# A change to a kernel

A Trainium2 kernel in raw Bass. Each change is traced through the code before it is run; then its result is given, and at the end why.

## The inputs

From the reference program:

~~~python
D_MODEL = 2048
BATCH = 1
SEQ = 256
DEPTH = 1
N_MEM = 256
MLA_HEADS = 16
QK_NOPE_DIM = 128
QK_ROPE_DIM = 64
V_HEAD_DIM = 128
KV_LORA_RANK = 512
QK_HEAD_DIM = QK_NOPE_DIM + QK_ROPE_DIM
SOFTMAX_SCALE = QK_HEAD_DIM ** -0.5
ROPE_THETA = 10000.0
Q_BLOCK = 128
LRU_WIDTH = D_MODEL
LRU_BLOCKS = 16
LRU_BLOCK_DIM = LRU_WIDTH // LRU_BLOCKS
LRU_CONV_WIDTH = 4
LRU_C = 8.0
X_HEADS = 4
X_HEAD_DIM = 128
D_FF = 5632
FFN_CONV_WIDTH = 3
EPS = 1e-6
Q_COLS = MLA_HEADS * QK_HEAD_DIM
IN_SIZES = (Q_COLS, KV_LORA_RANK, QK_ROPE_DIM, LRU_WIDTH, LRU_WIDTH, D_MODEL, D_MODEL)
IN_COLS = sum(IN_SIZES)
IN_SPLIT_IDX = tuple(int(v) for v in np.cumsum(IN_SIZES)[:-1])
kernel_name = "hybrid_mla_rglru_gated_merge_layer"
~~~

The reference program's inputs, by name, type and shape:

~~~text
x: float32 [1, 256, 2048]
mem: float32 [1, 256, 2048]
positions: int32 [1, 256]
g_pre_mix: float32 [1, 2048]
g_post_mix: float32 [1, 2048]
w_in: float32 [1, 2048, 11840]
g_ckv: float32 [1, 512]
w_ukv: float32 [1, 512, 4096]
w_o_mla: float32 [1, 2048, 2048]
w_conv_lru: float32 [1, 4, 2048]
b_conv_lru: float32 [1, 2048]
w_rg: float32 [1, 16, 128, 128]
b_rg: float32 [1, 16, 128]
w_ig: float32 [1, 16, 128, 128]
b_ig: float32 [1, 16, 128]
lru_lambda: float32 [1, 2048]
w_o_lru: float32 [1, 2048, 2048]
w_out: float32 [1, 2048, 2048]
g_pre_x: float32 [1, 2048]
g_post_x: float32 [1, 2048]
g_mem: float32 [1, 2048]
w_cq: float32 [1, 2048, 512]
w_ck: float32 [1, 2048, 512]
w_cv: float32 [1, 2048, 512]
w_co: float32 [1, 512, 2048]
g_pre_ffn: float32 [1, 2048]
g_post_ffn: float32 [1, 2048]
w_up: float32 [1, 2048, 11264]
w_fconv: float32 [1, 3, 11264]
b_fconv: float32 [1, 11264]
w_down: float32 [1, 5632, 2048]
~~~

## The kernel

This version passes the check below. Parts that the changes do not touch are left out, as marked.

~~~python
from contextlib import ExitStack
import concourse.bass as bass
from concourse import mybir
F32 = mybir.dt.float32
F32R = mybir.dt.float32r
I32 = mybir.dt.int32
ALU = mybir.AluOpType
ACT = mybir.ActivationFunctionType
AX = mybir.AxisListType.X
P = 128
D = 2048
T = 256
KT = D // P
HEADS, NOPE, ROPE = 16, 128, 64
QH = NOPE + ROPE
# ... lines 16 to 22 left out
SLOTS = 4
LEAD = 2
# ... lines 25 to 28 left out
OFF_GL = OFF_GM + D
# ... lines 30 to 43 left out
DN_HALF = [("plain", 1), ("plain", 3), ("first", 0), ("made", 0), ("first", 2), ("made", 2),
           ("plain", 5), ("first", 4), ("made", 4), ("first", 6), ("made", 6), ("plain", 7)]
DN_LAST = [[("plain", 1), ("plain", 3), ("first", 0), ("made", 0), ("first", 2), ("made", 2),
            ("first", 4), ("made", 4), ("plain", 5)],
           [("single", 0), ("single", 1), ("plain", 1), ("plain", 2), ("plain", 3), ("plain", 4), ("plain", 5)]]
DN_PLANS = [[(kind, pair, h) for h in range(2) for kind, pair in halves[h]] for halves in ([DN_HALF] * 2, [DN_HALF] * 2, DN_LAST)]
GL_PLAN = [[("plain", 0), ("plain", 2), ("plain", 4), ("first", 1), ("made", 1), ("first", 3),
# ... lines 51 to 56 stand in the diff
def dn_last_made(n, h):
    return [c for c in DN_MADE[n] if c in DN_ENTRIES[n][h]][-1]
NEG = -1e30
G_PRE_MIX, G_POST_MIX, G_PRE_X, G_POST_X, G_MEM, G_PRE_FFN, G_POST_FFN, B_CONV = range(0, 128, 16)
W_CONV, B_RG, B_IG, LAM, G_CKV = 128, 192, 208, 224, 240
W_F, B_F = 256, 640
# ... lines 63 to 76 stand in the diff
    def __init__(self, after, trips, ends, crosses=True, twice=()):
        self.trips, self.ends, self.n = trips, ends, len(ends)
        self.p0 = after.p_end if after else 0
        self.t0 = after.t_end if after else 0
        self.g0 = after.g_end if after else 0
        self.x0 = after.x_end if after else 0
        self.used, self.done, g = [], [], 0
        for e in ends:
            self.done += [g + j + 1 for j in range(e)]
            g += max(e, 1)
            self.used.append(g)
        self.steps, self.tiles = g, sum(ends)
        self.p_end = self.p0 + self.n * trips
        self.t_end = self.t0 + self.tiles * trips
        self.g_end = self.g0 + self.steps * trips
        self.x_end = self.x0 + (self.tiles * trips if crosses else 0)
        self.twice = (after.twice if after else []) + [self.p0 + c for c in twice]
        assert self.n % SLOTS == 0 and (not twice or trips == 1)
    def p(self, i, c):
        return i * self.n + self.p0 + c
    def t(self, i, j):
        return i * self.tiles + self.t0 + j
    def x(self, i, j):
        return i * self.tiles + self.x0 + j
    def g(self, i, off):
        return i * self.steps + self.g0 + off
    def landed(self, i, c):
        at = self.p0 + c
        more = sum(q <= at and q % SLOTS == at % SLOTS for q in self.twice)
        return i * (16 * self.n // SLOTS) + 16 * (at // SLOTS + 1 + more)
class Tally:
    def __init__(self, eng, sem):
        self.eng, self.sem, self.n, self.off = eng, sem, 0, 0
    def mark(self, ins):
        ins.then_inc(self.sem, 1)
        self.n += 1
        return ins
    def now(self):
        return self.off + self.n
    def wait(self):
        self.eng.wait_ge(self.sem, self.now())
    def link(self, ins):
        self.mark(ins)
        self.wait()
PH_A = Phase(None, 1, [0] * 7 + [1])
PH_Q0 = Phase(PH_A, 1, [0, 0, 0, 3])
PH_UKV = Phase(PH_Q0, 2, [4] * 4)
PH_Q = Phase(PH_UKV, HEADS // 2 - 1, [0, 0, 0, 3])
PH_GM = Phase(PH_Q, 2, [0, 0, 0, 2] * 2, crosses=False)
PH_OM = Phase(PH_GM, 2, [0, 0, 0, 2] * 2, crosses=False)
PH_LRU = Phase(PH_OM, 8, [0, 2, 0, 2])
PH_GL, PH_OL = [], []
# ... lines 129 to 135 stand in the diff
PH_CO = Phase(PH_CV, 1, [0] * 4)
PH_UP, PH_DN, _last = [], [], PH_CO
for _first, _count in GROUPS:
    PH_UP.append(Phase(_last, _count // 2, [0, 2, 0, 2]))
    _n = len(PH_DN)
    PH_DN.append(Phase(PH_UP[-1], 1, [0] * len(DN_PLANS[_n]), twice=DN_FIRST[_n]))
    _last = PH_DN[-1]
PIECES = _last.p_end
def build(nc, a, out):
    def w3(ap):
        return ap.rearrange("(k p) c -> p k c", p=P)
    w_in, w_ukv, w_om, w_ol, w_out = (w3(a[n][0]) for n in ("w_in", "w_ukv", "w_o_mla", "w_o_lru", "w_out"))
    w_ck, w_cv, w_cq, w_co = (w3(a[n][0]) for n in ("w_ck", "w_cv", "w_cq", "w_co"))
    w_up, w_dn = w3(a["w_up"][0]), w3(a["w_down"][0])
# ... lines 150 to 155 left out
    with ExitStack() as ctx:
        def sb(name, shape, dt=F32):
            return ctx.enter_context(nc.sbuf_tensor(name, shape, dt))
        def sem(name):
            return ctx.enter_context(nc.semaphore(name))
        raw = sb("raw", [P, SLOTS, 2048])
# ... lines 162 to 167 stand in the diff
        asp = sb("asp", [P, KT, 2 * T], F32R)
# ... lines 169 to 174 stand in the diff
        ones = sb("ones", [P, P])
        mask = sb("mask", [P, 3 * P])
        pos_i = sb("pos_i", [P, T + 1], I32)
        cur = sb("cur", [P, 512])
# ... lines 179 to 181 left out
        ps = ctx.enter_context(nc.psum_tensor("ps", [P, 8, 512], F32))
        g_x, big_b = cols_in[:, 0:KT], cols_in[:, KT:KT + KT * T].rearrange("p (k t) -> p k t", k=KT)
        def s(c, n=1):
            return scr[:, c * T:(c + n) * T]
        a_tok = big_a[:, :, :].rearrange("p (m k) t -> p m (k t)", m=2)
        b_tok = big_b[:, :, :].rearrange("p (m k) t -> p m (k t)", m=2)
# ... lines 188 to 193 stand in the diff
        LAST = [slice(D - 512 + h * T, D - 512 + (h + 1) * T) for h in range(2)]
        yg = scr[:, :].rearrange("p (m d) -> p m d", m=2)
        ckv_tok = scr[:, 0:4 * T].rearrange("p (m d) -> p m d", m=2)
        ckv_junk = [s(8, 2), s(10, 2)]
        ckv_diag, x_diag = ([cur[:, n * P:(n + 1) * P] for n in at] for at in ((0, 1), (2, 3)))
        X_ROW, invf = pos_i[:, 0:T].bitcast(F32), pos_i[:, T:T + 1].bitcast(F32)
        HT = [scr[:, n * 512:(n + 1) * 512].rearrange("p (k t) -> p k t", k=2) for n in range(2)]
# ... lines 201 to 212 left out
        H_FORM = s(4, 2)
# ... lines 214 to 216 left out
        g_res = scr[:, 4 * T:12 * T]
        junk, junk3 = ([scr[:, n * T:(n + 2) * T] for n in at] for at in ((0, 2), (12, 14)))
# ... lines 219 to 224 left out
        FORM = s(8, 2)
# ... lines 226 to 228 left out
        hi_done, lo_done, gemm_step = sem("hi_done"), sem("lo_done"), sem("gemm_step")
# ... lines 230 to 243 left out
        h_scaled, h_hi, h_lo = sem("h_scaled"), sem("h_hi"), sem("h_lo")
# ... lines 245 to 256 left out
        merged_out, m_turned, m_hi, m_lo = sem("merged_out"), sem("m_turned"), sem("m_hi"), sem("m_lo")
        mem_sq, mem_cols_in, mem_hi, mem_lo, mem_diag_made, mem_row_mm, mem_row_out = (
            sem(n) for n in ("mem_sq", "mem_cols_in", "mem_hi", "mem_lo", "mem_diag_made", "mem_row_mm", "mem_row_out"))
        rms_ready = sem("rms_ready")
        g_mix_in, wo_mm, wo_sq, wo_gain = (sem(n) for n in ("g_mix_in", "wo_mm", "wo_sq", "wo_gain"))
# ... lines 262 to 271 left out
        y_kept, fm_raw, fm_hi, fm_lo, sums_step, sums_made, q1_out, dn_out = (
            sem(n) for n in ("y_kept", "fm_raw", "fm_hi", "fm_lo", "sums_step", "sums_made", "q1_out", "dn_out"))
        h_form_raw, h_form_hi, h_form_lo, gl_q1, gl_done, gl_out, gl_gate, ol_done, ol_out = (
# ... lines 275 to 285 stand in the diff
            else:
                eng.wait_ge(co_mm, n + 1)
        def wo_cols(n):
            return n // 2 % 2, slice((n // 4) * 1024 + (n % 2) * 512, (n // 4) * 1024 + (n % 2 + 1) * 512)
        def quarter(b):
            return slice(b * 512, (b + 1) * 512)
        half = RANK + ROPE
        def dn_plain_bank(h, m, b):
            return 4 * h + 2 * m + b
        def free_step(ph, c):
            return ph.g(0, ph.used[c - SLOTS]) if c >= SLOTS else ph.g0
        def load_cols(eng, n):
            k, count = X_GROUPS[n]
            cols = slice(KT + k * T if n else 0, KT + (k + count) * T)
            eng.dma_start(cols_in[:, cols], a["x_cols"][:, cols]).then_inc(x_in[n], 16)
        def load_rows(eng, m):
            eng.dma_start(a_tok[:, m, :], x_tok[:, m, :]).then_inc(x_rows_in[m], 16)
        def load_half(eng, c, k):
            eng.dma_start(raw[:, c, k * half:(k + 1) * half], w_in[:, 2 * c + k, OFF_CKV:OFF_LX]).then_inc(
# ... lines 305 to 321 left out
        block = ctx.enter_context(nc.Block())
        def rounds(eng, ph, body, first_apart=False, last_apart=False):
# ... lines 324 to 334 left out
        def _(sp):
            def piece(ph, i, c, k, cols, src):
                if not isinstance(i, int) or ph.p(i, c) >= SLOTS:
                    sp.wait_ge(lo_done, ph.p(i, c) - SLOTS + 1)
                slot = (ph.p0 + c) % SLOTS
                dst = raw[:, slot, 0:k * cols].rearrange("p (k c) -> p k c", k=k)
                sp.dma_start(dst, src).then_inc(landed[slot], 16)
# ... lines 342 to 344 left out
            def plain(ph, w, base=0):
# ... lines 346 to 397 left out
            def first_blocks(ph, c, w, k, c0):
                slot = (ph.p0 + c) % SLOTS
                sp.wait_ge(lo_done, ph.p(0, c) - SLOTS + 1)
                sp.dma_start(raw[:, slot, 512:1024], w[:, k, c0 + 512:c0 + 1024]).then_inc(landed[slot], 16)
                sp.dma_start(raw[:, slot, 1024:2048], w[:, k + 1, c0:c0 + 1024]).then_inc(landed[slot], 16)
            def made_sums(ph, c, at):
                slot = (ph.p0 + c) % SLOTS
                sp.wait_ge(lo_done, ph.p(0, c) - SLOTS + 1)
                sp.wait_ge(sums_step, sums_ready(at))
                sp.dma_start(raw[:, slot, 0:1024], sums[at]).then_inc(landed[slot], 16)
            for h in range(2):
                for c, (kind, pair) in enumerate(GL_PLAN[h]):
                    c0, k = OFF_GL + 1024 * h, 2 * pair
                    if kind == "plain":
                        piece(PH_GL[h], 0, c, 2, 1024, w_in[:, k:k + 2, c0:c0 + 1024])
                    elif kind == "first":
                        first_blocks(PH_GL[h], c, w_in, k, c0)
                    else:
# ... lines 416 to 424 stand in the diff
            for c in range(4):
                piece(PH_CO, 0, c, 1, D, w_co[:, c:c + 1, :])
            for n, ((f0, fn), up, dn) in enumerate(zip(GROUPS, PH_UP, PH_DN)):
# ... lines 428 to 431 left out
                for c, (kind, pair, h) in enumerate(DN_PLANS[n]):
                    c0 = 1024 * h
# ... lines 434 to 445 left out
            def store(m, cols, count):
                sp.wait_ge(fin_out, count)
                sp.dma_start(out_tok[:, m, cols], out_sb[:, m, cols]).then_inc(out_stored, 16)
# ... lines 449 to 454 left out
        def _(pe):
# ... lines 456 to 466 left out
            def arrive(ph, i, c):
                pe.wait_ge(lo_done, ph.p(i, c) + 1)
# ... lines 469 to 533 left out
            def rows_mm(bank, src, k, m, c, cols, first, last):
                for t, (part, low) in enumerate(TERMS):
                    mm = pe.matmul(ps[:, bank, :], src[:, k, low * T + m * P:low * T + (m + 1) * P], wsp[:, c, part, cols],
                                   start=(first and t == 0), stop=(last and t == 2))
                return mm
# ... lines 539 to 602 left out
            def q_settled(ph, i, c):
# ... lines 604 to 606 left out
                for n, k, part in order:
                    j, w = Q_ORDER[n], T if part else 2 * T
                    last = (n, k, part) in ((0, 3, 0), (1, 3, 0), (2, 3, 1))
                    block = wsp[:, c % SLOTS, part, 0:8 * QH].rearrange("p (k c) -> p k c", k=4)[:, k, j * P:(j + 1) * P]
# ... lines 611 to 735 left out
            def turn_merged(ks):
                for k in ks:
                    if k % 4 == 0:
                        pe.wait_ge(merged_out, 2 * (k // 4) + 2)
                    if k >= 8 and k % 2 == 0:
                        pe.wait_ge(m_lo, k - 6)
                    turn(a_tok, k, 4 + k // 2 % 4, (k % 2) * T, m_turned)
            def form_mm(bank, lhs, slot, block, first, last):
                for t, (part, low) in enumerate(TERMS):
                    mm = pe.matmul(ps[:, bank, :], lhs(low), wsp[:, slot, part, quarter(block)],
                                   start=(first and t == 0), stop=(last and t == 2))
                return mm
            def gl_half(h):
                ph, (q1, q6, q7, q5) = PH_GL[h], range(4)
                def x_mm(c, k, m, b, first=False, last=False):
                    at = (k % 2) * 1024 + b * 512
                    return rows_mm(dn_plain_bank(1, m, b), hsp, k, m, c % SLOTS, slice(at, at + 512), first, last)
                def block(k, m):
                    return lambda low: hsp[:, k, low * T + m * P:low * T + (m + 1) * P]
                def form(pair, f):
                    return lambda low: h_forms[:, pair // 2, f, low, :]
                for c, (kind, pair) in enumerate(GL_PLAN[h]):
                    slot, k0, k1 = c % SLOTS, 2 * pair, 2 * pair + 1
# ... lines 759 to 792 left out
            def ol_half(h):
# ... lines 794 to 797 left out
                for c in range(8):
                    arrive(ph, 0, c)
                    ks = (2 * c, 2 * c + 1)
                    if c == 0 and h == 0:
                        pe.wait_ge(hrg_lo, KT)
                    if c == 0:
                        for n, freed in enumerate((1, 1, 2, 4)):
                            pe.wait_ge(gl_out, 8 * h + freed)
# ... lines 806 to 817 left out
                    mm.then_inc(gemm_step, 1)
                    if h == 1 and c == 3:
                        pe.wait_ge(gl_out, 16)
                        turn_merged(range(8))
# ... lines 822 to 850 stand in the diff
                        pe.wait_ge(x2_out, k // 2 + 2)
                    if k >= 8 and k % 2 == 0:
                        pe.wait_ge(x2_lo, k - 6)
# ... lines 854 to 860 stand in the diff
            for c in range(4):
                wide_piece(PH_CQ, 0, c, hsp, ready=lambda k: pe.wait_ge(x2_lo, k + 1))
            def x_scores(h):
# ... lines 864 to 947 left out
            for n, ((f0, fn), up, dn) in enumerate(zip(GROUPS, PH_UP, PH_DN)):
# ... lines 949 to 984 left out
                def dn_half(h):
                    q1, q6, q7, q5 = (4 * (1 - h) + b for b in range(4))
                    def x_mm(c, k, m, b, first=False, last=False):
                        at = (k % 2) * 1024 + b * 512
                        return rows_mm(dn_plain_bank(h, m, b), hsp, k, m, c % SLOTS, slice(at, at + 512), first, last)
                    def block(k, m):
                        return lambda low: hsp[:, k, low * T + m * P:low * T + (m + 1) * P]
                    def form(pair, f):
                        return lambda low: forms[:, pair // 2, f, low, :]
                    mine = DN_ENTRIES[n][h]
                    firsts, mades = ([c for c in mine if c in kept[n]] for kept in (DN_FIRST, DN_MADE))
                    for c in mine:
                        (kind, pair, _), slot = DN_PLANS[n][c], c % SLOTS
                        k0, k1 = 2 * pair, 2 * pair + 1
# ... lines 999 to 1051 left out
                def tiles(c):
                    kind, pair, _ = DN_PLANS[2][c]
# ... lines 1054 to 1078 left out
                for h in range(2):
                    for c in held:
                        for k in tiles(c):
                            mm = tail_mm(c, k, 1, 1, first=(h == 1 and k == tiles(held[0])[0]), last=(k == fn - 1),
                                         cols=h, bank=0 if h else 7)
# ... lines 1084 to 1090 left out
        def _(act):
# ... lines 1092 to 1094 left out
            def hi(ph, i, c):
                p0 = ph.p0 + c
                if isinstance(i, int) and ph.p(i, c) >= PIECES:
                    return
                if c >= SLOTS and c - SLOTS < ph.n:
                    act.wait_ge(gemm_step, ph.g(i, ph.used[c - SLOTS]))
                elif isinstance(i, int) and i and ph.n == SLOTS:
                    act.wait_ge(gemm_step, ph.g(i - 1, ph.used[c]))
                elif not isinstance(i, int) or ph.g(i, 0) > 0:
                    act.wait_ge(gemm_step, ph.g(i, 0))
                act.wait_ge(landed[p0 % SLOTS], ph.landed(i, c))
                n = piece_size(ph, i, c)
                act.activation(wsp[:, p0 % SLOTS, 0, 0:n], raw[:, p0 % SLOTS, 0:n], ACT.Copy).then_inc(hi_done, 1)
# ... lines 1108 to 1129 left out
            def half_high(c, k):
                act.wait_ge(landed[c] if k else first_in[c], 16)
                cols = slice(k * half, (k + 1) * half)
# ... lines 1133 to 1295 left out
            def made_high(ph, c, at):
                slot = (ph.p0 + c) % SLOTS
                act.wait_ge(gemm_step, free_step(ph, c))
                act.wait_ge(landed[slot], ph.landed(0, c))
                act.wait_ge(sums_made, at + 1)
                act.activation(wsp[:, slot, 0, :], raw[:, slot, :], ACT.Copy).then_inc(hi_done, 1)
            def first_high(ph, c):
                slot = (ph.p0 + c) % SLOTS
                act.wait_ge(gemm_step, free_step(ph, c))
                act.wait_ge(landed[slot], ph.landed(0, c))
                act.activation(wsp[:, slot, 0, 512:2048], raw[:, slot, 512:2048], ACT.Copy).then_inc(hi_done, 1)
            def gl_half(h):
                ph = PH_GL[h]
                for c in range(LEAD, len(GL_PLAN[h]) + LEAD):
# ... lines 1310 to 1317 left out
                    if c == GL_FIRST[h][-1] + 3:
                        act.wait_ge(gemm_step, ph.g(0, ph.used[GL_FIRST[h][-1]]))
                        if h:
                            act.wait_ge(merged_out, 4)
                        act.activation(OLG[0][1], ps[:, 0, :], ACT.Copy).then_inc(gl_q1, 1)
            def ol_half(h):
                ph = PH_OL[h]
                for c in range(LEAD, 8 + LEAD):
                    hi(ph, 0, c)
                    if h == 1 and c == 2:
                        act.wait_ge(gemm_step, PH_GL[1].g_end)
                        act.dma_start(big_b[:, :, :], mem_cols).then_inc(mem_cols_in, 16)
                    if c == 4:
                        for n in range(4):
                            act.wait_ge(gl_out, 8 * h + 5 + n)
# ... lines 1333 to 1339 left out
            def mem_high(ks):
                for k in ks:
                    act.activation(asp[:, k, 0:T], big_b[:, k, :], ACT.Copy, scale=par[:, G_MEM + k:G_MEM + k + 1]).then_inc(mem_hi, 1)
            def square(out_, in_, norm, m, b):
# ... lines 1344 to 1374 stand in the diff
                    act.activation(hsp[:, k, 0:T], ps[:, 4 + (k // 2) % 4, (k % 2) * T:(k % 2 + 1) * T], ACT.Copy,
                                   scale=par[:, G_PRE_X + k:G_PRE_X + k + 1]).then_inc(x2_hi, 1)
            def x2_square(ns):
                for n in ns:
# ... lines 1379 to 1382 left out
                    square(junk[n % 2], a_tok[:, m, quarter(b)], 1, m, b).then_inc(x2_sq, 1)
            for c in range(4):
                hi(PH_CK, 0, c + LEAD)
                if c == 0:
                    wo_square(range(4, 8))
                    root2(4, 0, slice(0, 2))
                    act.wait_ge(wo_gain, 8)
                    act.dma_start(g_res, a["g_post_x"].to_broadcast([P, D])).then_inc(g_x_in, 16)
# ... lines 1391 to 1484 left out
            for n, ((f0, fn), up, dn) in enumerate(zip(GROUPS, PH_UP, PH_DN)):
                def up_round(i, first=False, formed=None, ahead=None):
# ... lines 1487 to 1517 left out
                    for e in range(2):
                        act.wait_ge(hid_out, i * 2 + f0 + e + 1)
                        act.activation(hsp[:, bass.ds(i * 2 + e, 1), 0:T].rearrange("p a t -> p (a t)"), HID[e],
                                       ACT.Copy).then_inc(hid_hi, 1)
# ... lines 1522 to 1531 left out
                def q1_keep(h):
                    act.wait_ge(gemm_step, dn.g(0, dn.used[dn_last_made(n, h)]))
# ... lines 1534 to 1536 left out
                    act.activation(kept, ps[:, 4 * (1 - h), :], ACT.Copy).then_inc(q1_out, 1)
                for c in range(LEAD, dn.n + LEAD):
                    if c == DN_FIRST[n][0]:
                        pass
# ... lines 1541 to 1547 stand in the diff
                        if set(DN_ENTRIES[n][h]) & set(DN_MADE[n]) and c == dn_last_made(n, h) + 2:
                            q1_keep(h)
                    if n == 2 and c == dn.n - 2:
                        act.wait_ge(gemm_step, dn.g(0, dn.used[dn_last_made(2, 0)]))
# ... lines 1552 to 1554 left out
            def y_square(m, cols, at):
                act.activation(sq_junk[:, cols], y_tok[:, m, cols], ACT.Square, accum_out=st[:, at:at + 1]).then_inc(fin_sq, 1)
# ... lines 1557 to 1594 left out
        def _(dve):
            own = Tally(dve, dve_self)
            def lo(ph, i, c):
                p0 = ph.p0 + c
                if isinstance(i, int) and ph.p(i, c) >= PIECES:
                    return
                dve.wait_ge(hi_done, ph.p(i, c) + 1)
                n, slot = piece_size(ph, i, c), p0 % SLOTS
                dve.tensor_tensor(wsp[:, slot, 1, 0:n], raw[:, slot, 0:n], wsp[:, slot, 0, 0:n].bitcast(F32),
                                  ALU.subtract).then_inc(lo_done, 1)
# ... lines 1605 to 1616 left out
            def newton(v, root_, r0, r):
# ... lines 1618 to 1621 left out
                ins = dve.tensor_tensor(r, r, r0, ALU.mult)
# ... lines 1623 to 1638 left out
            def half_low(c, k):
                dve.wait_ge(hi_done if k else first_hi, c + 1)
                cols = slice(k * half, (k + 1) * half)
# ... lines 1642 to 1721 left out
            def q_out(ph, i):
                low, high = slice(0, 64), slice(64, P)
                moves = {1: [(low, QRAW, low), (high, QN[1], low)],
                         2: [(low, QN[1], high), (high, QRAW, high)]}
                for n, b in enumerate(Q_ORDER):
                    dve.wait_ge(cross_done, ph.x(i, n) + 1)
                    if b == 0:
                        ins = dve.tensor_tensor(QN[0], ps[:, b, 0:T], cr[:, n, :], ALU.add)
                    else:
                        for src, dst, to in moves[b]:
                            ins = dve.tensor_tensor(dst[to, :], ps[src, b, 0:T], cr[src, n, :], ALU.add)
# ... lines 1733 to 1754 left out
            def attention(u, ph, i, between, per=0):
# ... lines 1756 to 1759 left out
                for e in range(2):
                    dve.wait_ge(scores_done, u * 2 + e + 1)
                    for q in range(2):
                        cols = slice(P * q, P * q + P * (q + 1))
# ... lines 1764 to 1815 left out
            def h_form_sums(n):
                two = HT[n % 2]
                f7_f5, f6, f3 = (H_FORM[:, a * P:b * P] for a, b in ((0, 2), (2, 3), (3, 4)))
# ... lines 1819 to 1854 left out
            def lru(i):
# ... lines 1856 to 1865 left out
                for d in (1, 2, 3):
                    for e in range(2):
                        dve.wait_ge(dve_self, own.now() - 1 + (e if d == 3 else 0))
                        ins = dve.scalar_tensor_tensor(out=XC[e][:, d:T], in0=XR[e][:, 0:T - d],
# ... lines 1870 to 1903 left out
            def sums_rest(ph, c):
                first, made = (raw[:, (ph.p0 + at) % SLOTS, :] for at in (c, c + 1))
                for at in (c, c + 1):
                    dve.wait_ge(landed[(ph.p0 + at) % SLOTS], ph.landed(0, at))
                own.link(dve.tensor_tensor(made[:, 1024:1536], made[:, 0:512], first[:, 1024:1536], ALU.add))
                dve.tensor_tensor(made[:, 1536:2048], made[:, 1024:1536], first[:, 1536:2048], ALU.add).then_inc(sums_made, 1)
            def first_low(ph, c):
                slot = (ph.p0 + c) % SLOTS
                dve.wait_ge(hi_done, ph.p(0, c) + 1)
                dve.tensor_tensor(wsp[:, slot, 1, 512:2048], raw[:, slot, 512:2048], wsp[:, slot, 0, 512:2048].bitcast(F32),
                                  ALU.subtract).then_inc(lo_done, 1)
            def gl_products(h):
                _, q6, q7, q5 = (ps[:, b, :] for b in range(4))
# ... lines 1917 to 1936 left out
            def ol_merge(h):
# ... lines 1938 to 1945 left out
                for b in range(2):
                    for m in range(2):
                        dve.wait_ge(ol_out, 4 * h + 2 * m + b + 1)
                        g = a_tok[:, m, quarter(2 * h + b)]
                        dve.tensor_tensor(g, g, OLG[m][b], ALU.add).then_inc(merged_out, 1)
# ... lines 1951 to 1970 left out
            def mem_low(ks):
                for k in ks:
                    dve.wait_ge(mem_hi, k + 1)
                    dve.scalar_tensor_tensor(out=asp[:, k, T:2 * T], in0=big_b[:, k, :],
                                             scalar=par[:, G_MEM + k:G_MEM + k + 1], in1=asp[:, k, 0:T].bitcast(F32),
                                             op0=ALU.mult, op1=ALU.subtract).then_inc(mem_lo, 1)
            def wo_gains(ns):
# ... lines 1978 to 1998 stand in the diff
                    dve.scalar_tensor_tensor(out=x, in0=b_tok[:, m, quarter(b)], scalar=nst[:, 0, 14 + m:15 + m], in1=x,
                                             op0=ALU.mult, op1=ALU.add).then_inc(x2_out, 1)
            def x2_low(ks):
                for k in ks:
                    dve.wait_ge(x2_hi, k - k % 2 + 2)
                    dve.scalar_tensor_tensor(out=hsp[:, k, T:2 * T], in0=ps[:, 4 + (k // 2) % 4, (k % 2) * T:(k % 2 + 1) * T],
                                             scalar=par[:, G_PRE_X + k:G_PRE_X + k + 1], in1=hsp[:, k, 0:T].bitcast(F32),
                                             op0=ALU.mult, op1=ALU.subtract).then_inc(x2_lo, 1)
# ... lines 2007 to 2086 left out
            def x3_add(m, b, cols=None, done=None):
                cols = quarter(b) if cols is None else cols
# ... lines 2089 to 2137 left out
            for part in range(2):
                cols = slice(part * 1024, part * 1024 + 1024)
                dve.wait_ge(hi_done, PH_UP[0].p(0, 2) + 1)
                ins = dve.tensor_tensor(wsp[:, 2, 1, cols], raw[:, 2, cols], wsp[:, 2, 0, cols].bitcast(F32), ALU.subtract)
# ... lines 2142 to 2151 left out
            for n, ((f0, fn), up, dn) in enumerate(zip(GROUPS, PH_UP, PH_DN)):
# ... lines 2153 to 2221 left out
                def products_out(h):
                    _, q6, q7, q5 = (ps[:, 4 * (1 - h) + b, :] for b in range(4))
# ... lines 2224 to 2226 left out
                    if n == 0:
                        v, w, q1 = V_SUM, y_at(h, 1, 1), y_at(h, 0, 1)
                    else:
                        v, w, q1 = V_SUM, W_SUM, Q1_KEPT
# ... lines 2231 to 2280 left out
            def gain(m, b, done=None):
                cols = quarter(b)
# ... lines 2283 to 2286 left out
                ins = dve.tensor_tensor(yg[:, m, cols], y_tok[:, m, cols], g_row[:, cols], ALU.mult)
# ... lines 2288 to 2349 left out
        def _(pool):
# ... lines 2351 to 2363 left out
            def attention(u):
                if not isinstance(u, int):
                    pool.wait_ge(pv_done, u)
                pool.tensor_copy(cur[:, :].rearrange("p (e t) -> p e t", e=2), big_a[:, bass.ds(u * 2, 2), :]).then_inc(kv_cur, 1)
                pool.tensor_copy(scr[:, 768:1280].rearrange("p (m d) -> p m d", m=2), b_tok[:, :, bass.ds(u * T, T)]).then_inc(kv_cur, 1)
# ... lines 2369 to 2377 left out
            with pool.Fori(1, HEADS // 2) as u:
                attention(u)
            sums_done = [0]
# ... lines 2381 to 2387 stand in the diff
                    pool.wait_ge(sums_step, sums_done[0])
                for at in range(first, last):
                    for e in range(2):
                        pool.dma_start(sums[at][:, e * 512:e * 512 + 512], block(at, 0, 0)).then_inc(sums_step, 16)
                step()
                for at in range(first, last):
                    pool.dma_start(sums[at][:, 0:512], block(at, 0, 1), accum_op=ALU.add).then_inc(sums_step, 16)
                    pool.dma_start(sums[at][:, 512:1024], block(at, 1, 0), accum_op=ALU.add).then_inc(sums_step, 16)
                step()
# ... lines 2397 to 2404 left out
            def lru(i):
# ... lines 2406 to 2408 left out
                for e in range(2):
                    pool.wait_ge(gates_act, i * 4 + 2 * e + 2)
                    own.mark(pool.tensor_tensor(IG[e], IG[e], XC[e], ALU.mult))
                    pool.wait_ge(lru_root, i * 2 + e + 1)
                    pool.wait_ge(lru_rc, i * 2 + e + 1)
                    own.mark(pool.tensor_tensor(SQT[e], SQT[e], RC[e], ALU.mult))
                    own.link(pool.tensor_scalar(RC[e], RC[e], 2.0, -1.0, ALU.mult, ALU.add))
                    pool.tensor_tensor(SQT[e], SQT[e], IG[e], ALU.mult).then_inc(lru_a, 1)
                assert own.n == n0 + 6
# ... lines 2418 to 2425 stand in the diff
                    pool.wait_ge(fm_lo, pair + 4 * n)
                pool.wait_ge(hid_out, pair * 4 + (16 * n + 2))
                f7_f5, f6, f3 = (FORM[:, a * P:b * P] for a, b in ((0, 2), (2, 3), (3, 4)))
                both = scr[:, 12 * T:14 * T].rearrange("p (e t) -> p e t", e=2)
                own.link(pool.tensor_tensor(f7_f5.rearrange("p (e t) -> p e t", e=2), both[:, 0, :].rearrange("p (e t) -> p e t", e=2),
                                            both[:, :, P:2 * P], ALU.subtract))
                own.link(pool.tensor_tensor(f6, FORM[:, P:2 * P], A11, ALU.subtract))
                pool.tensor_tensor(f3, f6, A12, ALU.add).then_inc(fm_raw, 1)
# ... lines 2434 to 2455 left out
def kernel(**inputs):
# ... lines 2457 to 2464 left out
    for at, name in TABLES:
        cols = np.asarray(inputs[name][0]).reshape(-1, P).T
# ... lines 2467 to 2470 left out
    for name in ("x", "mem"):
        cols = np.asarray(inputs[name][0]).T.reshape(KT, P, T).transpose(1, 0, 2)
# ... lines 2473 to 2483 left out
~~~

## The check

Each version is built for the chip and then run in the instruction-level simulator with its race detector on. The run must end, and the outputs must be finite and agree with the reference within bounds. A version can fail by a data race, a semaphore race, a deadlock, NaN or inf, wrong values, a read of memory that it has not written, or a refusal by the build. The simulator fills memory that was never written with NaN and refuses most reads of bytes that still belong to an earlier tile.

## Change 1, to the kernel above

~~~diff
--- before.py
+++ after.py
@@ -51,6 +51,10 @@
             ("made", 3), ("first", 5), ("made", 5), ("first", 7), ("made", 7), ("plain", 6)],
            [("plain", 0), ("plain", 2), ("first", 1), ("made", 1), ("first", 3), ("made", 3),
             ("plain", 4), ("first", 5), ("made", 5), ("first", 7), ("made", 7), ("plain", 6)]]
+WO_PLAN = [("plain", pair) for pair in range(8)] + [
+    ("plain", 0), ("plain", 1), ("plain", 2), ("first", 4), ("made", 4), ("first", 5), ("made", 5),
+    ("first", 6), ("made", 6), ("first", 7), ("made", 7), ("plain", 3)]
+WO_FIRST, WO_MADE = ([c for c, (kind, _) in enumerate(WO_PLAN) if kind == name] for name in ("first", "made"))
 GL_FIRST, GL_MADE = ([[c for c, (kind, _) in enumerate(plan) if kind == name] for plan in GL_PLAN] for name in ("first", "made"))
 DN_FIRST, DN_MADE = ([[c for c, (kind, _, _) in enumerate(plan) if kind == name] for plan in DN_PLANS] for name in ("first", "made"))
 DN_ENTRIES = [[[c for c, (_, _, half) in enumerate(plan) if half == h] for h in range(2)] for plan in DN_PLANS]
@@ -63,14 +67,20 @@
 SUMS = [(OFF_GL + 1024 * h, 2 * GL_PLAN[h][c][1]) for h in range(2) for c in GL_MADE[h]]
 GL_SUMS = len(SUMS)
 DN_SUMS = {}
-for _n in (2, 0, 1):
+for _n in (2, None, 0, 1):
+    if _n is None:
+        WO_SUMS = len(SUMS)
+        SUMS += [(1024, 2 * WO_PLAN[c][1]) for c in WO_MADE]
+        continue
     DN_SUMS[_n] = len(SUMS)
     SUMS += [(1024 * DN_PLANS[_n][c][2], GROUPS[_n][0] + 2 * DN_PLANS[_n][c][1]) for c in DN_MADE[_n]]
-SUM_BATCHES = [(0, 3), (3, 6), (6, 8), (8, 11), (11, 14), (14, 17), (17, 19), (19, 22), (22, 25), (25, 27)]
+SUM_BATCHES = [(0, 3), (3, 6), (6, 8), (8, 11), (11, 13), (13, 15), (15, 18), (18, 21), (21, 23), (23, 26), (26, 29), (29, 31)]
 def gl_sum(h, c):
     return len(GL_MADE[0]) * h + GL_MADE[h].index(c)
 def dn_sum(n, c):
     return DN_SUMS[n] + DN_MADE[n].index(c)
+def wo_sum(c):
+    return WO_SUMS + WO_MADE.index(c)
 def sums_ready(at):
     return 16 * 4 * [last for first, last in SUM_BATCHES if first <= at < last][0]
 class Phase:
@@ -129,7 +139,7 @@
 for _half in range(2):
     PH_GL.append(Phase(PH_OL[-1] if PH_OL else PH_LRU, 1, [0] * 12, twice=GL_FIRST[_half]))
     PH_OL.append(Phase(PH_GL[-1], 1, [0] * 8))
-PH_WO = Phase(PH_OL[-1], 4, [0] * 4)
+PH_WO = Phase(PH_OL[-1], 1, [0] * len(WO_PLAN), twice=WO_FIRST)
 PH_CK = Phase(PH_WO, 1, [0, 2, 0, 2])
 PH_CQ = Phase(PH_CK, 1, [0, 2, 0, 2])
 PH_CV = Phase(PH_CQ, 1, [0, 2, 0, 2])
@@ -162,6 +172,7 @@
         sb("cols_pad", [P, 16])
         cols_in_at = nc.sbuf_base
         cols_in = sb("cols_in", [P, KT + KT * T])
+        scr_at = nc.sbuf_base
         scr = sb("scr", [P, 4096])
         wsp = sb("wsp", [P, SLOTS, 2, 2048], F32R)
         hsp = sb("hsp", [P, KT, 2 * T], F32R)
@@ -169,6 +180,7 @@
         big_a_at = nc.sbuf_base
         big_a = sb("big_a", [P, KT, T])
         forms = nc.alloc_sbuf_tensor_at("forms", [P, 4, 4, 2, P], F32R, offset=big_a_at)
+        cr_at = nc.sbuf_base
         cr = sb("cr", [P, 4, T])
         par = sb("par", [P, 6 * P])
         ident = sb("ident", [P, P])
@@ -188,6 +200,10 @@
         out_sb = raw[:, 0:2, :]
         x3_tok, y_tok = a_tok, b_tok
         h_forms = nc.alloc_sbuf_tensor_at("h_forms", [P, 4, 4, 2, P], F32R, offset=cols_in_at + 4 * KT)
+        WO_FORMS = [nc.alloc_sbuf_tensor_at(f"wo_form{n}", [P, 4, 2, P], F32R, offset=at) for n, at in enumerate((
+            cr_at, scr_at + 4 * 12 * T, cols_in_at + 4 * (KT + 1024), cols_in_at + 4 * (KT + 3072)))]
+        WO_RAW = cur[:, :]
+        WO_V = cur[:, :]
         sums = nc.dram_tensor("sums", (len(SUMS), P, 1024), F32, kind="Internal").ap()
         x3_kept = nc.dram_tensor("x3_kept", (P, 2, D), F32, kind="Internal").ap()
         g_row, sq_junk = raw[:, 2, :], raw[:, 3, :]
@@ -275,11 +291,14 @@
             sem(n) for n in ("h_form_raw", "h_form_hi", "h_form_lo", "gl_q1", "gl_done", "gl_out", "gl_gate", "ol_done", "ol_out"))
         fin_sq, fin_out, y_half, y_part, y_gain, fin_scale, fin_diag, fin_mm, fin_first = (
             sem(n) for n in ("fin_sq", "fin_out", "y_half", "y_part", "y_gain", "fin_scale", "fin_diag", "fin_mm", "fin_first"))
+        wo_forms = len(WO_FORMS)
         def wo_ready(eng, n):
             if n % 4 == 3:
-                eng.wait_ge(gemm_step, PH_WO.g0 + 8 * (n // 4 + 1))
+                eng.wait_ge(gemm_step, PH_WO.g(0, PH_WO.used[7 if n == 3 else -1]))
             else:
                 eng.wait_ge(wo_mm, 3 * (n // 4) + n % 4 + 1)
+        def wo_res(n):
+            return b_tok[:, n // 2 % 2, 1024 + (n % 2) * 512:1536 + (n % 2) * 512]
         def co_ready(eng, n):
             if n == 7:
                 eng.wait_ge(gemm_step, PH_CO.g_end)
@@ -416,9 +435,14 @@
                         made_sums(PH_GL[h], c, gl_sum(h, c))
                 for c in range(8):
                     piece(PH_OL[h], 0, c, 2, 1024, w_ol[:, 2 * c:2 * c + 2, 1024 * h:1024 * h + 1024])
-            for p in range(16):
-                k, c0 = 2 * (p % 8), (p // 8) * 1024
-                piece(PH_WO, p // 4, p % 4, 2, 1024, w_out[:, k:k + 2, c0:c0 + 1024])
+            for c, (kind, pair) in enumerate(WO_PLAN):
+                k, c0 = 2 * pair, (c // 8 > 0) * 1024
+                if kind == "plain":
+                    piece(PH_WO, 0, c, 2, 1024, w_out[:, k:k + 2, c0:c0 + 1024])
+                elif kind == "first":
+                    first_blocks(PH_WO, c, w_out, k, c0)
+                else:
+                    made_sums(PH_WO, c, wo_sum(c))
             plain(PH_CK, w_ck)
             plain(PH_CQ, w_cq)
             plain(PH_CV, w_cv)
@@ -822,29 +846,65 @@
             for h in range(2):
                 gl_half(h)
                 ol_half(h)
-            for p in range(16):
-                arrive(PH_WO, p // 4, p % 4)
-                if p < 8:
-                    pe.wait_ge(m_lo, 2 * p + 2)
-                pair = (2 * (p % 8), 2 * (p % 8) + 1)
-                def wo_mm_(k, m, b):
+            def wo_piece(c):
+                kind, pair = WO_PLAN[c]
+                slot, k0, k1 = c % SLOTS, 2 * pair, 2 * pair + 1
+                q1, q6, q7, q5 = range(4)
+                def x_mm(k, m, b, first=False, last=False):
                     at = (k % 2) * 1024 + b * 512
-                    return rows_mm(4 * (p // 8) + 2 * m + b, hsp, k, m, p % 4, slice(at, at + 512), k == 0, k == KT - 1)
-                if p == 0:
+                    return rows_mm((0 if c < 8 else 4) + 2 * m + b, hsp, k, m, slot, slice(at, at + 512), first, last)
+                def block(k, m):
+                    return lambda low: hsp[:, k, low * T + m * P:low * T + (m + 1) * P]
+                def form(f):
+                    return lambda low: WO_FORMS[pair - 4][:, f, low, :]
+                arrive(PH_WO, 0, c)
+                if c < 8:
+                    pe.wait_ge(m_lo, 2 * c + 2)
+                if c == 8:
+                    pe.wait_ge(h_scaled, KT // 2 + 4)
+                if c == WO_FIRST[0]:
+                    pe.wait_ge(wo_gain, 4)
+                if kind == "first":
+                    pe.wait_ge(h_form_lo, wo_forms + pair - 4 + 1)
+                if c == 0:
                     for n in range(4):
                         pe.wait_ge(ol_out, 4 + n + 1)
-                        for k in pair:
-                            mm = wo_mm_(k, n // 2, n % 2)
-                else:
-                    for k in pair:
+                        for k in (k0, k1):
+                            mm = x_mm(k, n // 2, n % 2, first=(k == 0))
+                elif c == 7:
+                    for k in (k0, k1):
                         for m in range(2):
                             for b in range(2):
-                                mm = wo_mm_(k, m, b)
-                                if k == KT - 1 and (m, b) != (1, 1):
+                                mm = x_mm(k, m, b, last=(k == k1))
+                                if k == k1 and (m, b) != (1, 1):
                                     mm.then_inc(wo_mm, 1)
+                elif c == len(WO_PLAN) - 1:
+                    for m in range(2):
+                        for b in range(2):
+                            for k in (k0, k1):
+                                mm = x_mm(k, m, b, last=(k == k1))
+                            if (m, b) != (1, 1):
+                                mm.then_inc(wo_mm, 1)
+                elif kind == "plain":
+                    for k in (k0, k1):
+                        for m in range(2):
+                            for b in range(2):
+                                mm = x_mm(k, m, b, first=(c == 8 and k == k0))
+                elif kind == "first":
+                    form_mm(q1, block(k0, 0), slot, 1, c == WO_FIRST[0], c == WO_FIRST[-1])
+                    form_mm(dn_plain_bank(1, 0, 1), block(k1, 0), slot, 3, False, False)
+                    mm = form_mm(dn_plain_bank(1, 0, 0), form(3), slot, 2, False, False)
+                else:
+                    first, last = c == WO_MADE[0], c == WO_MADE[-1]
+                    form_mm(q5, form(1), slot, 0, first, last)
+                    form_mm(q7, form(0), slot, 1, first, last)
+                    form_mm(q6, form(2), slot, 2, first, last)
+                    mm = form_mm(dn_plain_bank(1, 1, 1), block(k1, 1), slot, 3, False, False)
                 mm.then_inc(gemm_step, 1)
-                if p < 2:
-                    turn_merged(range(8 + 4 * p, 12 + 4 * p))
+            for c in range(len(WO_PLAN)):
+                wo_piece(c)
+                if c < 2:
+                    turn_merged(range(8 + 4 * c, 12 + 4 * c))
             def turn_x2(c):
                 for k in X2_TURNS[c]:
                     if k % 4 == 0:
@@ -854,7 +914,7 @@
                     turn(a_tok, k, 4 + k // 2 % 4, (k % 2) * T, x2_turned)
             enter(PH_CK, [0, 1, 2, 3])
             pe.wait_ge(mem_lo, KT)
-            pe.wait_ge(wo_gain, 4)
+            pe.wait_ge(gl_out, 16 + 4)
             for u in range(2):
                 wide_unit(PH_CK, 0, u, asp, between=turn_x2, low_first=(None if u else (0, 2), None))
             enter(PH_CQ, [0, 1, 2, 3])
@@ -1344,31 +1404,65 @@
                 return act.activation(out_, in_, ACT.Square, accum_out=nst[:, norm, 4 * m + b:4 * m + b + 1])
             def wo_square(ns):
                 for n in ns:
-                    wo_ready(act, n)
+                    if n < 4:
+                        wo_ready(act, n)
                     m, b = n // 2 % 2, 2 * (n // 4) + n % 2
+                    if n == 0:
+                        act.wait_ge(h_form_raw, wo_forms + 4)
                     if n >= 2:
                         act.wait_ge(wo_sq, n - 1)
-                    square(junk[n % 2], ps[:, n, :], 0, m, b).then_inc(wo_sq, 1)
+                    if n >= 4:
+                        act.wait_ge(gl_out, 16 + n + 1)
+                    square(junk[n % 2], wo_res(n) if n >= 4 else ps[:, n, :], 0, m, b).then_inc(wo_sq, 1)
+            def wo_copy(n):
+                act.wait_ge(merged_out, 8)
+                if n >= 2:
+                    act.wait_ge(h_form_raw, wo_forms + n - 1)
+                act.activation(HT[n % 2], ps[:, 4 + n, :].rearrange("p (k t) -> p k t", k=2), ACT.Copy).then_inc(h_scaled, 1)
+            def wo_form_high(n):
+                act.wait_ge(h_form_raw, wo_forms + n + 1)
+                if n == 2:
+                    act.wait_ge(mem_lo, KT)
+                act.activation(WO_FORMS[n][:, :, 0, :], WO_RAW.rearrange("p (f t) -> p f t", f=4), ACT.Copy).then_inc(h_form_hi, 1)
             def root2(n, norm, ms):
                 root(n, nst[:, norm, 10 + ms.start:10 + ms.stop], nst[:, norm, 8 + ms.start:8 + ms.stop])
-            for p in range(16):
-                hi(PH_WO, p // 4, p % 4 + LEAD)
+            for c in range(LEAD, len(WO_PLAN) + LEAD):
+                if c in WO_FIRST:
+                    first_high(PH_WO, c)
+                elif c in WO_MADE:
+                    made_high(PH_WO, c, GL_SUMS + WO_MADE.index(c))
+                else:
+                    hi(PH_WO, 0, c)
+                p = c - LEAD
                 if p in (1, 2):
                     merged_hi(range(4 + 4 * p, 8 + 4 * p))
                 if p == 2:
                     act.wait_ge(merged_out, 8)
                     act.dma_start(g_res, a["g_post_mix"].to_broadcast([P, D])).then_inc(g_mix_in, 16)
                 if p == 3:
+                    wo_copy(0)
                     act.wait_ge(mem_cols_in, 16)
                     act.wait_ge(gemm_step, PH_OL[1].g_end)
                     mem_high(range(8))
-                if p == 6:
-                    mem_high(range(8, KT))
+                    wo_copy(1)
                 if p == 4:
                     act.wait_ge(m_lo, KT)
                     act.dma_start(a_tok, x_tok).then_inc(x2_in, 16)
+                    wo_form_high(0)
+                    wo_copy(2)
+                    mem_high(range(8, KT))
+                if p == 5:
+                    wo_form_high(1)
+                    wo_copy(3)
+                if p == 6:
+                    wo_form_high(2)
+                if p == 7:
+                    wo_form_high(3)
                 if p == 8:
                     wo_square(range(4))
+                if c == WO_MADE[-1] + 2:
+                    act.wait_ge(gemm_step, PH_WO.g(0, PH_WO.used[WO_MADE[-1]]))
+                    act.activation(wo_res(1), ps[:, 0, :], ACT.Copy).then_inc(gl_q1, 1)
             def x2_high(ks):
                 for k in ks:
                     act.wait_ge(x2_turned, k - k % 2 + 2)
@@ -1541,7 +1635,7 @@
                     elif c in DN_FIRST[n]:
                         first_high(dn, c)
                     elif c in DN_MADE[n]:
-                        made_high(dn, c, GL_SUMS + len(DN_MADE[0]) * n + DN_MADE[n].index(c))
+                        made_high(dn, c, GL_SUMS + len(WO_MADE) + len(DN_MADE[0]) * n + DN_MADE[n].index(c))
                     else:
                         hi(dn, 0, c)
                     for h in range(2):
@@ -1978,21 +2072,69 @@
                 for n in ns:
                     dve.wait_ge(wo_sq, n + 1)
                     m, cols = wo_cols(n)
-                    dve.tensor_tensor(b_tok[:, m, cols], ps[:, n, :], g_res[:, cols], ALU.mult).then_inc(wo_gain, 1)
+                    part = ps[:, n, :] if n < 4 else wo_res(n)
+                    dve.tensor_tensor(b_tok[:, m, cols], part, g_res[:, cols], ALU.mult).then_inc(wo_gain, 1)
+            def wo_form_sums(n):
+                two = HT[n % 2]
+                f7_f5, f6, f3 = (WO_RAW[:, a * P:b * P] for a, b in ((0, 2), (2, 3), (3, 4)))
+                dve.wait_ge(h_scaled, KT // 2 + n + 1)
+                own.mark(dve.tensor_tensor(f7_f5[:, 0:P], two[:, 0, 0:P], two[:, 0, P:2 * P], ALU.subtract))
+                own.link(dve.tensor_tensor(f7_f5[:, P:2 * P], two[:, 0, P:2 * P], two[:, 1, P:2 * P], ALU.subtract))
+                own.link(dve.tensor_tensor(f6, WO_RAW[:, P:2 * P], two[:, 0, 0:P], ALU.subtract))
+                dve.tensor_tensor(f3, f6, two[:, 1, 0:P], ALU.add).then_inc(h_form_raw, 1)
+            def wo_form_low(n):
+                dve.wait_ge(h_form_hi, wo_forms + n + 1)
+                f = WO_FORMS[n]
+                dve.tensor_tensor(f[:, :, 1, :], WO_RAW.rearrange("p (f t) -> p f t", f=4), f[:, :, 0, :].bitcast(F32),
+                                  ALU.subtract).then_inc(h_form_lo, 1)
+            def wo_products():
+                q6, q7, q5 = (ps[:, b, :] for b in (1, 2, 3))
+                dve.wait_ge(gemm_step, PH_WO.g(0, PH_WO.used[WO_MADE[-1]]))
+                dve.wait_ge(gl_q1, 3)
+                dve.tensor_tensor(WO_V, wo_res(1), q6, ALU.add).then_inc(gl_out, 1)
+                dve.wait_ge(gl_out, 16 + 1)
+                dve.tensor_tensor(wo_res(3), WO_V, q7, ALU.add).then_inc(gl_out, 1)
+                dve.tensor_tensor(wo_res(0), q5, WO_V, ALU.subtract).then_inc(gl_out, 1)
+                dve.wait_ge(gl_out, 16 + 2)
+                dve.tensor_tensor(wo_res(2), q5, wo_res(3), ALU.subtract).then_inc(gl_out, 1)
+            def wo_plain():
+                dve.wait_ge(gl_out, 16 + 4)
+                for n in range(4, 8):
+                    wo_ready(dve, n)
+                    dve.tensor_tensor(wo_res(n), wo_res(n), ps[:, n, :], ALU.add).then_inc(gl_out, 1)
             def make_diag(norm, m):
                 dve.tensor_scalar(diag[m], ident[:, :], nst[:, norm, 14 + m:15 + m], None, ALU.mult).then_inc(diag_made, 1)
-            for p in range(16):
-                lo(PH_WO, p // 4, p % 4 + LEAD)
+            for c in range(LEAD, len(WO_PLAN) + LEAD):
+                if c in WO_FIRST:
+                    sums_rest(PH_WO, c)
+                    first_low(PH_WO, c)
+                else:
+                    lo(PH_WO, 0, c)
+                p = c - LEAD
                 if p in (1, 2):
                     merged_lo(range(4 + 4 * p, 8 + 4 * p))
                 if p == 3:
+                    wo_form_sums(0)
                     mem_low(range(8))
+                if p == 4:
+                    wo_form_low(0)
+                    wo_form_sums(1)
+                    mem_low(range(8, KT))
+                if p == 5:
+                    wo_form_low(1)
+                    wo_form_sums(2)
                 if p == 6:
-                    mem_low(range(8, KT))
+                    wo_form_low(2)
+                    wo_form_sums(3)
+                if p == 7:
+                    wo_form_low(3)
                 if p == 8:
                     dve.wait_ge(g_mix_in, 16)
                     dve.wait_ge(mem_lo, KT)
                     wo_gains(range(4))
+                if c == WO_MADE[-1] + 2:
+                    wo_products()
+            wo_plain()
             def x2_add(b):
                 for m in range(2):
                     x = a_tok[:, m, quarter(b)]
@@ -2381,7 +2523,7 @@
             def weight_sums(first, last):
                 def block(at, k, b):
                     c0, k0 = SUMS[at]
-                    w = w_in if at < GL_SUMS else w_dn
+                    w = w_in if at < GL_SUMS else w_out if WO_SUMS <= at < WO_SUMS + len(WO_MADE) else w_dn
                     return w[:, k0 + k, c0 + b * 512:c0 + b * 512 + 512]
                 def step():
                     sums_done[0] += 16 * 2 * (last - first)
@@ -2418,8 +2560,11 @@
             rounds(pool, PH_LRU, lru, first_apart=True)
             y_mult(PH_LRU.trips - 1)
             own.n, own.off = n0 + 6 * PH_LRU.trips, 0
+            pool.wait_ge(gemm_step, PH_GL[0].g_end)
+            for batch in SUM_BATCHES[4:6]:
+                weight_sums(*batch)
             pool.wait_ge(gemm_step, PH_GL[1].g_end)
-            for batch in SUM_BATCHES[4:]:
+            for batch in SUM_BATCHES[6:]:
                 weight_sums(*batch)
             def form_sums(n, pair):
                 if not isinstance(pair, int) or 4 * n + pair:
~~~

### Trace

1. The diff in order.
- Module level: `WO_PLAN` (20 entries), `WO_FIRST`, `WO_MADE`; four WO entries inserted in `SUMS`; new `SUM_BATCHES`; `wo_sum`; `PH_WO` becomes one trip of 20 pieces with `twice=WO_FIRST`.
- Buffers: `WO_FORMS` over `cr`, `scr` and two parts of `big_b`; `WO_RAW` and `WO_V` over `cur`; `wo_res` in `b_tok`.
- SP: plain, first and made loads for w_out.
- PE: `wo_piece`, banks 0-3 then 4-7 plus q banks 0-3; the wait before CK moves to `gl_out`.
- ACT: `wo_copy`, `wo_form_high`, a q1 copy, a new `wo_square` source, a shifted DN made index.
- DVE: `wo_form_sums`, `wo_form_low`, `wo_products`, `wo_plain`.
- Pool: w_out in `weight_sums`; batches 4:6 start after GL[0].

2. Sum indices. GL has 4+4 made entries, so `GL_SUMS` is 8. DN n=2 takes 8..10, `WO_SUMS` is 11 and covers 11..14, n=0 takes 15..22, n=1 takes 23..30: 31 in all. The batches run contiguously to 31. Each entry raises `sums_step` by 64, and `sums_ready(11)` is 64*13, met by batch (11,13). The range `WO_SUMS <= at < 15` picks w_out. `sums_made` goes by order of use: 8 for GL, then 4 for WO, then DN at `GL_SUMS + len(WO_MADE) + ...`. All agree.

3. Phase counts. Firsts sit at 11, 13, 15, 17, mades at 12, 14, 16, 18, and the plain tail at 19. 20 is a multiple of 4, so slots and p0 stay aligned. Piece 11 (slot 3) has two DMAs, and `landed` adds 16 through `twice`, which later phases inherit. PE raises `gemm_step` once per piece, matching `[0] * 20`. `hi(PH_WO, 0, 20)` waits `used[16]`, the last user of slot 0.

4. Is the algebra right? Write a_mk and w_kb. The made slot holds S0=w00+w01, S1=w00+w10, S2=S0+w10, S3=S2+w11. Forms are f7=a00-a10, f5=a10-a11, f6=f5-a00, f3=f6+a01.
- q5-V with V=q1+q6 gives a00w00+a00w10-(a10-a11)w10. Adding f3·w10 gives a00w00+a01w10.
- q1 plus a01·w11 gives C01.
- V+q7 is w01(a10-a11)-a11(w00+w10); adding a11·S3 gives a10w01+a11w11.
- q5-(V+q7) gives a10w00+a11w10.

The outputs land in `wo_res(0..3)`, and `wo_plain` adds banks 4..7, where n=4 is (0,0) and n=7 is (1,1). The mapping holds.

5. Start and stop flags. Banks 0-3 start at k=0 and stop at k=15 in piece 7. Banks 4-7 start at c=8, k0, and stop in piece 19, grouped by bank. q1 starts at 11 and stops at 17; q5, q7, q6 run 12 to 18. Form products in banks 4, 5 and 7 use False/False inside the open group. PE enters q banks after `wo_gain` 4, which follows squares and gains of banks 0-3.

6. Source of the forms. `turn_merged` puts pairs 4..7 in banks 4..7 (k=8,9 in 4; k=14,15 in 7), and `wo_copy(n)` reads 4+n. ACT has already run `merged_hi(range(12,16))` at p=2, so the turns are complete. PE overwrites bank 4 at c=8 only after `h_scaled >= 12` and `m_lo` 16. The bases 8 for `h_scaled` and 4 for `h_form_raw` rest on left-out lines; `h_forms` has four pairs, which fits 4, and two tiles per pair would fit 8.

7. Could ACT `wo_copy(0)` meet DVE `merged_lo` on bank 4? The Trainium skill's PSUM page says that two engines reading one bank and quadrant together collide. At p=3 no `m_lo` wait stands before `wo_copy(0)` or `wo_copy(1)`; `m_lo, KT` comes at p=4. ACT must first finish `hi(4)`, four `merged_hi` calls and `hi(5)`, each `hi` covering 2048 elements. DVE, having finished `lo(3)`, reads banks 4 and 5 during `hi(4)`. Both are reads, so no bytes change. No printed wait excludes an overlap, but the paced order puts it far off. This stays a residual risk.

8. HT and WO_RAW reuse. `wo_copy(2)` overwrites HT[0] after `h_form_raw` 5, which the last op of sums(0) raises. Sums(1) rewrites `WO_RAW` after `wo_form_low(0)`, which waited on ACT's `h_form_hi` 5. Within sums, `link` waits before f6 and before f3. `junk` equals the HT ranges, and `wo_square(0)` waits `h_form_raw` 8. These close.

9. Placement of forms. Each is 4*2*128*4 = 4096 bytes. Form 0 fills `cr` exactly. Form 1 is scr floats 3072..4095, beyond `g_res` (1024..3071) and HT (0..1023). Forms 2 and 3 are big_b floats 1024..2047 and 3072..4095, the memory columns until `mem_lo` reaches KT; `wo_form_high(2)` waits for exactly that. OLG readers are done by `merged_out` 8. Other users of `cr` and `cur` in this window lie in left-out lines.

10. Do forms 2 and 3 collide with `wo_res`, which is b_tok cols 1024..2047, the same bytes? PE last reads a form in piece 18. ACT writes `wo_res(1)` after `used[18]`, and DVE waits on the same count. `wo_gains(range(4))` touches only cols 0..1023. Closed by `PH_WO.g(0, PH_WO.used[WO_MADE[-1]])`.

11. Products. `gl_q1` reaches 3 after the two earlier halves. `gl_out` goes 17, 18, 19, 20, with waits 17 and 18 before dependent reads, all increments by DVE. `wo_plain` waits 20 and raises it to 24; `wo_square(4)` waits 21 and the last waits 24. Later `wo_gains` run in place after `wo_sq`. CK writes low banks after `gl_out` 20, which includes ACT's read of bank 0 through `gl_q1`. Turns for x2 into banks 4..7 wait on `x2_out`, which DVE raises after `wo_plain`.

12. Is there a cycle? ACT p=4 `wo_form_high(0)` needs DVE p=3, which needs `hi(5)`: done. DVE p=4 needs ACT form_high(0) and copy(1): done by p=4. ACT p=6 needs DVE sums(2) at p=5 and `mem_lo` KT at p=4. ACT p=7 needs sums(3) at DVE p=6, which needs form_high(2). DVE at c=11 runs `sums_rest`, needing piece 12 landed; SP needs `lo_done` for piece 8 and the Pool sums, which start after GL[0]. DVE c=20 needs ACT c=20, whose `hi(20)` needs piece 16. `wo_plain` waits piece 19, needing only `lo(19)`. No cycle.

13. Weighing. Algebra, indices, slots and the new waits close. The riskiest new access is the `wo_res` write over forms 2 and 3, closed by the wait on piece 18. What remains is the unordered pair of reads in step 7 and hidden users of `cur` and `cr`. The forecast is a pass.

Verdict before the run: it passes the check (chance of passing: 77 in 100).

### Result

The version failed with a data race.

~~~text
PsumBankConflict: PSUM bank conflict (core 0): Activation READ(ps) and the earlier DVE READ(ps) both use PSUM bank 4, partitions 0-31, and nothing orders them: the earlier instruction is DVE instruction #722 and engine Activation is only synchronized with DVE instructions through #718.
Prior Instruction I-10927 : DVE TensorTensor wait:S[m_hi]>=10 out=[dt.float32r@hsp_set+4864:[[8192, 128], [1, 256]]] in=[dt.float32@ps_set+2304:[[4096, 128], [1, 256]], dt.float32@hsp_set+4608:[[8192, 128], [1, 256]]] op=AluOpType.subtract  update:S[m_lo]++1
Current Instruction I-7870 : ACT Activation wait:S[merged_out]>=8 out=[dt.float32@scr_set:[[4096, 128], [1, 512]]] in=[dt.float32@ps_set+2048:[[4096, 128], [1, 512]], 0, 1, 0] func=ActivationFunctionType.Copy  update:S[h_scaled]++1
~~~

## Trying a fix

Step 7 found this fault. ACT's read `ps_set+2048` is `wo_copy(0)`, waiting only `merged_out` 8; DVE's `ps_set+2304`, `hsp_set+4864` is `merged_lo` for k=9. Both use bank 4. Each copy, `wo_copy(1)` included, needs `m_lo` past its own pair: 10 + 2n.

~~~diff
--- before.py
+++ after.py
@@ -1416,4 +1416,5 @@
                     square(junk[n % 2], wo_res(n) if n >= 4 else ps[:, n, :], 0, m, b).then_inc(wo_sq, 1)
             def wo_copy(n):
+                act.wait_ge(m_lo, KT // 2 + 2 * n + 2)
                 act.wait_ge(merged_out, 8)
                 if n >= 2:
~~~

The waits are 10, 12, 14 and 16, so both low-part reads of bank 4+n end before its copy starts. DVE raises 10 and 12 at its p=1, which needs only ACT's p=1 work, so no cycle opens at ACT's p=3. Nothing is counted anew and no space is added. The remaining risk is a second fault that this one hid: a left-out user of `cr`, `cur` or the end of `scr`, or a base count that rests on left-out lines. Chance of passing: 77 in 100.

The patched version failed with a data race.

~~~text
RaceCondition: Single-core race (core 0)
WRITE(cur) without proper synchronization with prior op READ(cur) which is DVE instruction #744, but this WRITE is only synchronized with DVE instructions through #734.
Prior Instruction I-10974 : DVE TensorTensor wait:S[h_form_hi]>=5 out=[dt.float32r@wo_form0_51_set+128:[[1024, 128], [256, 4], [1, 128]]] in=[dt.float32@cur_set:[[512, 128], [1, 512]], dt.float32@wo_form0_51_set:[[1024, 128], [256, 4], [1, 128]]] op=AluOpType.subtract  update:S[h_form_lo]++1
Current Instruction I-10976 : DVE TensorTensor wait:S[h_scaled]>=10 out=[dt.float32@cur_set:[[512, 128], [1, 128]]] in=[dt.float32@scr_set+512:[[4096, 128], [1, 128]], dt.float32@scr_set+640:[[4096, 128], [1, 128]]] op=AluOpType.subtract  update:S[dve_self]++1
~~~

### A second try, on top of the first

The bank 4 fault is gone; a fault that it hid now shows. DVE #744 (I-10974, `h_form_hi` 5) is `wo_form_low(0)`, which reads all of `cur` as `WO_RAW`. I-10976 (`h_scaled` 10) is the first operation of `wo_form_sums(1)` and writes `cur` columns 0 to 127. It is synchronized only through #734: program order on DVE does not count as completion, and step 8 took it for that. Change 1 gave all four forms one `WO_RAW` with no wait between. `wo_form_low(n - 1)` raises `h_form_lo` to 4 + n, so `wo_form_sums(n)` must wait for that; the same slip stands at n = 2 and 3. `wo_products` rewrites `cur` after `gemm_step`, and PE had waited for `h_form_lo` 8, so it is ordered.

~~~diff
--- before.py
+++ after.py
@@ -2077,4 +2077,6 @@
                     dve.tensor_tensor(b_tok[:, m, cols], part, g_res[:, cols], ALU.mult).then_inc(wo_gain, 1)
             def wo_form_sums(n):
+                if n:
+                    dve.wait_ge(h_form_lo, wo_forms + n)
                 two = HT[n % 2]
                 f7_f5, f6, f3 = (WO_RAW[:, a * P:b * P] for a, b in ((0, 2), (2, 3), (3, 4)))
~~~

The waits are 5, 6 and 7, each raised by the DVE operation printed just before, so every rewrite of `cur` follows the last read and no cycle can arise. Reuse of `HT`, `WO_V` and `wo_res` already passes through waits on other semaphores. The base of 4 for `h_form_lo` agrees with PE's own wait. Remaining risks are later: left-out users of `cur` or `cr`, and the first and made pieces, which the run may not have reached. Chance of passing: 72 in 100.

The patched version passed the check.

The first patched run shows the bank 4 conflict gone, the second that both waits together satisfy the check; the patched version was not run on a chip. The patch cures both missing orders. ACT's copies give up overlap with DVE's low-part reads of their own bank, and nothing of the change is lost. For n=2 and 3 the new `m_lo` waits add nothing, since ACT at p=4 already waits for `m_lo` to reach `KT`. The body of `merged_lo` is in left-out lines: that tile k raises `m_lo` to k + 1 is taken from the first message and from PE's waits on `m_lo`. The base of 4 for `h_form_lo` likewise rests on left-out lines and on PE's wait.

## Why change 1 failed

Two rules decide the case. The first is on the Trainium skill's PSUM page and in the first message: two engines on one bank and quadrant conflict, reads against reads included. ACT raising `m_hi` orders DVE after ACT's `merged_hi`, but gives ACT nothing about DVE's later read. On a chip an actual overlap mostly gives wrong read data, and the run ends with status 1004. Whether these two reads would overlap there was not run.

The second comes from the second message: here the check asks for a wait or an explicit drain even between DVE's read and its later write of the same bytes. Whether a chip needs that wait was not run.

Before the change, `merged_lo` stood there without a `wo_copy` beside it, and PE's w_out matmuls reused banks 4 to 7 only after `m_lo` reached 16. `WO_RAW` and its rewrites did not exist.

The trace in hindsight. Step 7 went wrong. It found the exact pair and wrote "No printed wait excludes an overlap", then let it go because "Both are reads, so no bytes change" and because "the paced order puts it far off". The PSUM page it cited says that colliding readers mostly get wrong data. The length of earlier ACT work orders nothing, and the detector needs a semaphore path.

The printed code shows the gap: PE's `pe.wait_ge(m_lo, k - 6)` gives at most `m_lo` 8 at k=14, and piece 1 asks `m_lo` for only 4. Neither covers tile 9, which raises it to 10.

Step 13 then ranked a certain missing order as a residual risk and forecast a pass.

Step 8 ended with "These close", yet it left the rewrite of `WO_RAW` at n = 1, 2 and 3 without a wait on the read just before it. The wait on `h_form_hi` covers ACT's read of `WO_RAW`, but not DVE's own read in `wo_form_low(n - 1)`. The first try's run stopped on the pair at n = 1, and the patched version, with a wait on `h_form_lo`, passed.

To carry over. When a change adds a second engine's read of a PSUM bank, find a path of semaphore waits that orders it against every other engine's reads of that bank in the same quadrants, not only its writes. If the trace finds none, program pacing does not close the question. When one buffer is rewritten in turn, look also for a path of waits from the same engine's own last read of it, or an explicit drain, since the check does not take program order on DVE for either.
